# A change to a kernel

A Trainium2 kernel in raw Bass. Each change is traced through the code before it is run; then its result is given, and at the end why.

## The inputs

From the reference program:

~~~python
D_MODEL = 1024
BATCH = 1
SEQ = 256
DEPTH = 4
HEAD_DIM = 128
N_HEADS = D_MODEL // HEAD_DIM
N_DIFF_HEADS = D_MODEL // (2 * HEAD_DIM)
D_FF = 2816
ROPE_THETA = 500000.0
ROT_DIM = HEAD_DIM // 4
Q_BLOCK = 128
N_MIXERS = 3
EPS = 1e-6
NEG = -1e30
SB_NEG = -1e4
N_SB = (DEPTH + 2) // 3
N_DIFF = (DEPTH + 1) // 3
N_FOX = DEPTH // 3
kernel_name = "hybrid_sb_diff_fox_macaron"
F32 = jnp.float32
_drawn_inputs = setup_inputs
def setup_inputs(seed: int = 0) -> dict:
    key = jax.random.key(seed)
    ks = jax.random.split(key, 13)
    D, F = D_MODEL, D_FF
    x = jax.random.normal(ks[0], (BATCH, SEQ, D), F32)
    norm_g = 1.0 + 0.02 * jax.random.normal(ks[1], (DEPTH, 3, D), F32)
    final_g = 1.0 + 0.02 * jax.random.normal(ks[2], (D,), F32)
    ffn_w_gate = jax.random.normal(ks[3], (DEPTH, 2, D, F), F32) * D ** -0.5
    ffn_w_up = jax.random.normal(ks[4], (DEPTH, 2, D, F), F32) * D ** -0.5
    ffn_w_down = jax.random.normal(ks[5], (DEPTH, 2, F, D), F32) * F ** -0.5
    w_qkv = jax.random.normal(ks[6], (DEPTH, D, 3 * D), F32) * D ** -0.5
    w_o = jax.random.normal(ks[7], (DEPTH, D, D), F32) * D ** -0.5
    diff_lambda = 0.1 * jax.random.normal(ks[8], (N_DIFF, 4, HEAD_DIM), F32)
    diff_subln_g = 1.0 + 0.02 * jax.random.normal(ks[9], (N_DIFF, 2 * HEAD_DIM), F32)
    fox_w_f = jax.random.normal(ks[10], (N_FOX, D, N_HEADS), F32) * 0.5 * D ** -0.5
    fox_b_f = 2.0 + 0.1 * jax.random.normal(ks[11], (N_FOX, N_HEADS), F32)
    return {"x": x, "norm_g": norm_g, "final_g": final_g,
            "ffn_w_gate": ffn_w_gate, "ffn_w_up": ffn_w_up, "ffn_w_down": ffn_w_down,
            "w_qkv": w_qkv, "w_o": w_o,
            "diff_lambda": diff_lambda, "diff_subln_g": diff_subln_g,
            "fox_w_f": fox_w_f, "fox_b_f": fox_b_f}
def setup_inputs(seed=0):
    import zlib
    import numpy as np
    out = dict(_drawn_inputs(seed))
    spreads = {}
    factors = {'final_g': 7.805, 'diff_subln_g': 14.876, 'fox_b_f': 31.064, 'fox_w_f': 8.0}
    for name, (base, spread) in spreads.items():
        noise = np.random.default_rng([zlib.crc32(name.encode()), seed]).standard_normal(out[name].shape)
        drawn = base * np.exp(spread * noise) if base else spread * noise
        out[name] = __import__('jax').numpy.asarray(drawn.astype(out[name].dtype))
    for name, factor in factors.items():
        out[name] = (out[name] * factor).astype(out[name].dtype)
    return out
~~~

## The kernel

This version passes the check below. Parts that the changes do not touch are left out, as marked.

~~~python
import math
from contextlib import ExitStack
import numpy as np
import concourse.bass as bass
from concourse import mybir
F32 = mybir.dt.float32
F32R = mybir.dt.float32r
ALU = mybir.AluOpType
ACT = mybir.ActivationFunctionType
AX_X = mybir.AxisListType.X
P = 128
D, T, FF, DEPTH = 1024, 256, 2816, 4
HD = 128
DT = D // P
TB = T // P
COLS = 256
CHUNK = DT * COLS
HALF = CHUNK // 2
# ... lines 19 to 24 left out
PAIRS = D // COLS
# ... lines 26 to 43 left out
TRI = T + P
# ... lines 45 to 49 left out
C_ONES, C_IDENT, C_LATER, C_CUM = 0, 128, 256, 384
C_STRICT_T, C_CAUSAL, C_COS, C_SIN = 640, 1024, 1408, 1664
C_END = 1920
# ... lines 53 to 72 left out
def constants():
# ... lines 74 to 78 left out
    c[:, C_CUM:C_CUM + P] = a[:, None] <= a[None, :]
    c[:, C_CUM + P:C_CUM + 2 * P] = 1.0
# ... lines 81 to 92 left out
def phases():
    out, chunk, ffn = [], 0, 0
    for layer in range(DEPTH):
        for part in range(3):
            att = part == 1
            out.append((layer, 3 * layer + part, chunk, att, layer if att else ffn))
# ... lines 99 to 102 left out
def plan():
    uses, loads, users, places = [], [], [], {}
    for layer, n, c0, att, no in phases():
        order = ATT_ORDER if att else FFN_ORDER
        for w, (what, j) in enumerate(order, c0):
# ... lines 108 to 129 left out
def trunk(nc, stream, x_in, gains, consts, lam_in, subln_in, wf_in, bf_in, final_in, out):
    with ExitStack() as ctx:
        def sb(name, shape, dt=F32):
            return ctx.enter_context(nc.sbuf_tensor(name, shape, dt))
        def sem(name):
            return ctx.enter_context(nc.semaphore(name))
# ... lines 136 to 141 left out
        xn = sb("xn", [P, DT, 2, T], F32R)
        raw = sb("raw", [P, RAW, CHUNK])
        w_hi = sb("w_hi", [P, RING, CHUNK], F32R)
        w_lo = sb("w_lo", [P, RING, CHUNK], F32R)
        x = sb("x", [P, TB, D])
        with ExitStack() as extra_ctx:
            extra = extra_ctx.enter_context(nc.sbuf_tensor("extra", [P, 2, CHUNK], F32))
        xg = sb("xg", [P, 2, DT, T], F32R)
        m_hi = sb("m_hi", [P, 4, T], F32R)
        m_lo = sb("m_lo", [P, 4, T], F32R)
# ... lines 152 to 154 left out
        scratch = sb("scratch", [P, 4, 2 * TRI])
        wide = sb("wide", [P, DT, TRI])
        pair_h = sb("pair_h", [P, COLS])
        idle_in = pair_h[:, 0:P]
        with ExitStack() as cst_ctx:
            cst_r = cst_ctx.enter_context(nc.sbuf_tensor("cst_r", [P, C_END], F32R))
        cst = sb("cst", [P, C_END])
        gain = sb("gain", [P, NORMS, DT])
        r_row = sb("r_row", [P, T])
        sums = sb("sums", [P, 2, TB])
        final_gain = sb("final_gain", [P, D])
        mean = sb("mean", [P, TB])
        r_col = sb("r_col", [P, TB])
        half_neg = sb("half_neg", [P, TB])
        mean_apart = sb("mean_apart", [P, TB])
        r_apart = sb("r_apart", [P, TB])
        warm = sb("warm", [P, 1])
        row_max = sb("row_max", [P, 2, TB])
        neg_max = sb("neg_max", [P, 2, TB])
        row_sum = sb("row_sum", [P, 2, TB])
        row_inv = sb("row_inv", [P, 2, TB])
        lam_q = sb("lam_q", [P, 4])
        lam_p = sb("lam_p", [P, 2])
        lam_e = sb("lam_e", [P, 2])
        lam = sb("lam", [P, 2])
        subln = sb("subln", [P, 2])
        subln_s = sb("subln_s", [P, 2])
        wf = sb("wf", [P, DT, 8])
        wf_hi = sb("wf_hi", [P, DT, 8], F32R)
# ... lines 184 to 189 stand in the diff
        raw_loaded = [sem(f"raw_loaded{i}") for i in range(RAW)]
        ones_loaded = sem("ones_loaded")
        ident_loaded, const_loaded, gain_loaded = sem("ident_loaded"), sem("const_loaded"), sem("gain_loaded")
        x_loaded = sem("x_loaded0"), sem("x_loaded1")
        hi_ready = sem("hi_ready")
        lo_ready = sem("lo_ready")
        top_used = sem("top_used")
        acc_ready = sem("acc_ready")
        x_updated = sem("x_updated")
        turned_psum, turned_ready = sem("turned_psum"), sem("turned_ready")
        xg_hi_ready, xg_ready = sem("xg_hi_ready"), sem("xg_ready")
        squares_ready = sem("squares_ready")
        mean_ready, r_col_ready = sem("mean_ready"), sem("r_col_ready")
        r_diag_ready, r_row_psum, r_row_ready = sem("r_diag_ready"), sem("r_row_psum"), sem("r_row_ready")
        gu_psum = sem("gu_psum")
        b22_loaded, form_ready = sem("b22_loaded"), sem("form_ready")
        token_sums_ready, token_hi_ready, token_lo_ready = (
            sem("token_sums_ready"), sem("token_hi_ready"), sem("token_lo_ready"))
        part_psum, part_copied, pair_sums_ready = sem("part_psum"), sem("part_copied"), sem("pair_sums_ready")
        pair_silu_ready, pair_h_ready = sem("pair_silu_ready"), sem("pair_h_ready")
        normed_ready, xn_hi_ready, xn_ready = sem("normed_ready"), sem("xn_hi_ready"), sem("xn_ready")
        gate_rest_ready, gate_ready, own_silu_ready = sem("gate_rest_ready"), sem("gate_ready"), sem("own_silu_ready")
        up_rest_ready, up_ready, own_h_ready = sem("up_rest_ready"), sem("up_ready"), sem("own_h_ready")
        silu_ready, h_ready, h_psum = sem("silu_ready"), sem("h_ready"), sem("h_psum")
        h_hi_ready, h_split = sem("h_hi_ready"), sem("h_split")
        down_used = sem("down_used")
        out_used = sem("out_used")
        v_psum, v_ready = sem("v_psum"), sem("v_ready")
        qk_psum, qk_ready = sem("qk_psum"), sem("qk_ready")
        rope_in = sem("rope_in")
        scores_psum = sem("scores_psum")
# ... lines 221 to 227 stand in the diff
        pv_psum = sem("pv_psum")
        raw_half_loaded, hi_half_ready, lo_half_ready = sem("raw_half_loaded"), sem("hi_half_ready"), sem("lo_half_ready")
        osq_ready, ovar_psum, ovar_ready, or_ready, on_ready = (
            sem("osq_ready"), sem("ovar_psum"), sem("ovar_ready"), sem("or_ready"), sem("on_ready"))
        mix_hi_ready, mix_ready = sem("mix_hi_ready"), sem("mix_ready")
# ... lines 233 to 240 stand in the diff
        y_ready, stored = sem("y_ready"), sem("stored")
        last_gained_ready, last_ready = sem("last_gained_ready"), sem("last_ready")
        ones = cst[:, C_ONES:C_ONES + P]
# ... lines 244 to 249 stand in the diff
        sin = cst[0:ROT, C_SIN:C_SIN + T]
        xg_hi, xg_lo = xg[:, 0], xg[:, 1]
        wide_flat = wide[:].rearrange("p a b -> p (a b)")
        squares = [wide_flat[:, (BANKS + i) * HALF_D:(BANKS + i + 1) * HALF_D] for i in range(2)]
        attn = work[:, 2:4, 0:TRI]
        last_gained = wide_flat[:, 0:HALF_D]
        s_a, s_b, s_c = (scratch[:, i, :].rearrange("p (h c) -> p h c", h=2) for i in range(3))
        s_c_lo, s_c_hi = (scratch_r[:, i, :].rearrange("p (h c) -> p h c", h=2) for i in (1, 3))
        head_out = scratch[:, 3, 0:2 * T]
        silu_sb = [scratch[:, 2, tb * COLS:(tb + 1) * COLS] for tb in range(TB)]
        xn_hi, xn_lo = xn[:, :, 0, :], xn[:, :, 1, :]
# ... lines 261 to 267 stand in the diff
        def raw_at(place):
            return raw[:, place, :] if place < RAW else extra[:, place - RAW, :]
        def token_sum(i):
            return wide_flat[:, i * HALF_D:(i + 1) * HALF_D]
        S1, S2, S3, S4 = 1, 0, 4, 2
        def token_hi(i):
            if i in (S1, S2):
                at = 0 if i == S1 else 2
                return scratch_r[:, at:at + 2, 2 * T:2 * TRI]
            at = 5 if i == S3 else 3
            return wide_r[:, at * HALF_D:(at + 1) * HALF_D]
        def token_part(i, k):
            at = 0 if i == S1 else 2 if i == S2 else 5 if i == S3 else 3
            if i in (S1, S2):
                hi = scratch_r[:, at + k // 2, 2 * T + k % 2 * P:2 * T + (k % 2 + 1) * P]
            else:
                hi = wide_r[:, at * HALF_D + k * P:at * HALF_D + (k + 1) * P]
            return hi, wide_r[:, i * HALF_D + k * P:i * HALF_D + (k + 1) * P]
        def proj(w, c):
            return w[:, c % RING, :].rearrange("p (k n) -> p k n", k=DT)
        def down(w, c):
# ... lines 289 to 295 left out
        def xg_part(part, bank):
            return part[:, bank // TB * FIRST_KS:(bank // TB + 1) * FIRST_KS, bank % TB * P:(bank % TB + 1) * P]
# ... lines 298 to 329 left out
        def _(sp):
            def load(i):
                place, free = LOADS[i][4:]
                if free is not None:
# ... lines 334 to 350 left out
            for i, bank in enumerate(banks_of(NORMS - 1)):
# ... lines 352 to 378 left out
        def _(act):
# ... lines 380 to 384 left out
            def hi(c):
# ... lines 386 to 391 left out
                nc.scalar.activation(w_hi[:, c % RING, :], raw_at(place), ACT.Copy).then_inc(hi_ready, 1)
            def first_hi(half):
                if half == 0:
                    act.wait_ge(raw_half_loaded, 16)
                    nc.scalar.activation(w_hi[:, 0, 0:HALF], raw[:, 0, 0:HALF], ACT.Copy).then_inc(hi_half_ready, 1)
                else:
                    act.wait_ge(raw_loaded[0], 16)
                    nc.scalar.activation(w_hi[:, 0, HALF:], raw[:, 0, HALF:], ACT.Copy).then_inc(hi_ready, 1)
# ... lines 400 to 404 left out
            def ffn(layer, n, c0, _, f):
                split_to(c0 + (4 if n else 3))
                def hidden_hi(s, bank):
                    u = f * UNITS + s
                    act.wait_ge(h_psum, f * len(HIDDEN) + HIDDEN.index(s) + 1)
                    nc.scalar.activation(m_hi[:, u % 2 * 2:u % 2 * 2 + 2, :], halves(bank), ACT.Copy).then_inc(h_hi_ready, 1)
                def normed_hi(bank):
                    act.wait_ge(normed_ready, BANKS * f + bank + 1)
                    nc.scalar.activation(xg_part(xn_hi, bank), turned_gained(bank), ACT.Copy).then_inc(xn_hi_ready, 1)
                def token_sums_hi():
                    for i, which in enumerate((S3, S1, S2, S4)):
                        act.wait_ge(token_sums_ready, BANKS * f + i + 1)
                        source = halves(token_sum(which)) if which in (S1, S2) else token_sum(which)
                        nc.scalar.activation(token_hi(which), source, ACT.Copy).then_inc(token_hi_ready, 1)
# ... lines 419 to 434 left out
                def own_step_of(s):
# ... lines 436 to 443 left out
                    nc.scalar.activation(gate_rest, own_bank(0)[:, :, T:2 * T], ACT.Copy).then_inc(gate_rest_ready, 1)
# ... lines 445 to 452 left out
                    nc.scalar.activation(up_rest, own_bank(1)[:, :, T:2 * T], ACT.Copy).then_inc(up_rest_ready, 1)
# ... lines 454 to 456 left out
                    nc.scalar.activation(m_hi[:, u % 2 * 2:u % 2 * 2 + 2, :], up_sb, ACT.Copy).then_inc(h_hi_ready, 1)
                    if after or ahead:
                        split_to(g + 7)
                def pair_step(s):
                    p, q = f * len(SEVEN) + SEVEN.index(s), c0 + FFN_ORDER.index(("b11", s))
                    def copied(part, bank, place):
                        act.wait_ge(part_psum, len(PARTS) * p + part)
                        nc.scalar.activation(place, work[:, bank, :], ACT.Copy).then_inc(part_copied, 1)
# ... lines 465 to 486 left out
                        pair_step(s)
                split_to(c0 + FFN_CHUNKS + 2)
            def attention(layer, n, c0, _, kind):
                first = layer * PAIRS
                kind = KINDS[layer]
                def values(j):
                    split_to(c0 + ATT_ORDER.index(("v", j)) + 3)
                    act.wait_ge(v_psum, first + j + 1)
                    if j == 0:
                        act.wait_ge(r_col_ready, n + 1)
                    half, tb = j // TB, j % TB
                    nc.scalar.activation(v[:, tb, half * HALF_D:(half + 1) * HALF_D], work[:, V_BANK[j], :],
                                         ACT.Identity, scale=r_col[:, tb:tb + 1]).then_inc(v_ready, 1)
                act.preload_act_table_set("natural_log_exp_and_others")
                values(0)
                values(1)
                if layer == 0:
                    act.wait_ge(lam_psum, 1)
                    nc.scalar.activation(lam_e[:], work[:, 3, 0:2], ACT.Exp).then_inc(lam_exp, 1)
                if layer == 0:
# ... lines 507 to 512 stand in the diff
                    own_step()
                    nc.scalar.activation(fg[:, 1], fg[:, 1], ACT.Exp, scale=-1.0).then_inc(act_step, 1)
                    own_step()
                    nc.scalar.activation(fg[:, 2], fg[:, 1], ACT.Ln, bias=1.0).then_inc(f_ln, 1)
                values(2)
                values(3)
                def weights(b):
                    if kind == STICK:
                        act.wait_ge(logw_ready, KINDS[:layer].count(STICK) * PAIRS + b - first + 1)
                        nc.scalar.activation(w_t[:], s_b, ACT.Exp).then_inc(w_ready, 1)
                    else:
                        maps = 1 if kind == DIFF else 2
                        act.wait_ge(mixed_psum, b + 1)
                        nc.scalar.activation(w_t[:, 0:maps], attn[:, 0:maps], ACT.Copy).then_inc(w_ready, 1)
                def mix(b):
                    act.wait_ge(pv_psum, b + 1)
                    slot = 2 * (b % 2)
                    if kind != DIFF:
                        nc.scalar.activation(m_hi[:, slot:slot + 2, :], halves(work[:, 0, :]),
                                             ACT.Copy).then_inc(mix_hi_ready, 1)
                        return
                    if b == first + PAIRS - 1:
# ... lines 535 to 539 left out
                        nc.scalar.activation(scratch[:, 2, 0:2 * T], work[:, 0, :], ACT.Square).then_inc(osq_ready, 1)
                        return
                    nc.scalar.activation(head_out, work[:, 0, :], ACT.Copy)
                    nc.scalar.activation(scratch[:, 2, 0:2 * T], work[:, 0, :], ACT.Square).then_inc(osq_ready, 1)
                def sub_norm(b):
                    act.wait_ge(ovar_ready, b - first + 1)
                    nc.scalar.activation(scratch[:, 2, 0:T], scratch[:, 2, 0:T], ACT.Ln).then_inc(act_step, 1)
                    own_step()
                    nc.scalar.activation(scratch[:, 2, 0:T], scratch[:, 2, 0:T], ACT.Exp, scale=-0.5).then_inc(or_ready, 1)
# ... lines 549 to 555 left out
                def exponentials(a):
                    act.wait_ge(scores_ready, a + 1)
                    if kind == STICK:
# ... lines 559 to 563 left out
                        act.wait_ge(stick_ready, KINDS[:layer].count(STICK) * PAIRS + a - first + 1)
                        nc.scalar.activation(s_c_hi, s_c, ACT.Copy).then_inc(stick_hi_ready, 1)
                    else:
                        for h in range(2):
                            for tb, cols in enumerate(ROWS):
# ... lines 569 to 597 left out
            def gained_hi(n, bank):
                act.wait_ge(turned_ready, BANKS * n + bank + 1)
                nc.scalar.activation(xg_part(xg_hi, bank), turned_gained(bank), ACT.Copy).then_inc(xg_hi_ready, 1)
# ... lines 601 to 628 left out
            for half in range(2):
                part = slice(half * HALF, (half + 1) * HALF)
                act.dma_start(raw[:, 0, part], stream[0, :, part]).then_inc(raw_loaded[0] if half else raw_half_loaded, 16)
# ... lines 632 to 638 left out
        def _(dve):
            split = [0]
            own = [0]
            def done(ins):
                own[0] += 1
                ins.then_inc(dve_step, 1)
                dve.wait_ge(dve_step, own[0])
            def lo(c):
                place = USES[c][3]
                dve.wait_ge(hi_ready, c + 1)
                nc.vector.tensor_tensor(w_lo[:, c % RING, :], raw_at(place), w_hi[:, c % RING, :].bitcast(F32),
                                        ALU.subtract).then_inc(lo_ready, 1)
            def form(what, q):
                no, j = USES[q][1:3]
                p = no * len(SEVEN) + SEVEN.index(j)
                place = {part: USES[q + PAIR_ORDER.index(part)][3] for part in PAIR_ORDER}
                b11, b12, b21, b22 = (raw_at(place[part]) for part in ("b11", "t3", "b21", "b22"))
                if what == "t1":
# ... lines 657 to 659 left out
                    ins = nc.vector.tensor_tensor(raw_at(SUMS), b12, b11, ALU.subtract)
                elif what == "t3":
                    dve.wait_ge(b22_loaded, 16 * (p + 1))
                    ins = nc.vector.tensor_tensor(b12, b22, b12, ALU.subtract)
# ... lines 664 to 667 left out
                else:
                    dve.wait_ge(lo_ready, q + PAIR_ORDER.index("t2") + 1)
                    ins = nc.vector.tensor_tensor(raw_at(SUMS), b21, raw_at(SUMS), ALU.subtract)
                ins.then_inc(form_ready, 1)
            def first_lo(half):
                if half == 0:
                    dve.wait_ge(hi_half_ready, 1)
                    nc.vector.tensor_tensor(w_lo[:, 0, 0:HALF], raw[:, 0, 0:HALF], w_hi[:, 0, 0:HALF].bitcast(F32),
                                            ALU.subtract).then_inc(lo_half_ready, 1)
                else:
                    dve.wait_ge(hi_ready, 1)
                    nc.vector.tensor_tensor(w_lo[:, 0, HALF:], raw[:, 0, HALF:], w_hi[:, 0, HALF:].bitcast(F32),
                                            ALU.subtract).then_inc(lo_ready, 1)
# ... lines 681 to 689 left out
            def norm_diag(n):
                dve.wait_ge(r_col_ready, n + 1)
                for tb in range(TB):
                    ins = nc.vector.tensor_scalar(r_diag[:, tb * P:(tb + 1) * P], ident, r_col[:, tb:tb + 1], None,
                                                  ALU.mult)
# ... lines 695 to 698 left out
            def ffn(layer, n, c0, _, f):
# ... lines 700 to 704 left out
                def hidden_lo(s, bank):
                    u = f * UNITS + s
                    dve.wait_ge(h_hi_ready, u + 1)
                    nc.vector.tensor_tensor(m_lo[:, u % 2 * 2:u % 2 * 2 + 2, :], halves(bank),
                                            m_hi[:, u % 2 * 2:u % 2 * 2 + 2, :].bitcast(F32),
                                            ALU.subtract).then_inc(h_split, 1)
                def normed(bank):
                    row = r_row[:, bank % TB * P:(bank % TB + 1) * P]
                    nc.vector.tensor_tensor(turned_gained(bank), turned_gained(bank),
                                            row.unsqueeze(1).broadcast_to([P, FIRST_KS, P]),
                                            ALU.mult).then_inc(normed_ready, 1)
                def normed_lo(bank):
                    dve.wait_ge(xn_hi_ready, BANKS * f + bank + 1)
                    nc.vector.tensor_tensor(xg_part(xn_lo, bank), turned_gained(bank), xg_part(xn_hi, bank).bitcast(F32),
                                            ALU.subtract).then_inc(xn_ready, 1)
                def token_sums():
                    nc.vector.tensor_tensor(token_sum(S3), token_sum(0), token_sum(1), ALU.subtract).then_inc(token_sums_ready, 1)
                    nc.vector.tensor_tensor(token_sum(S1), token_sum(1), token_sum(3), ALU.add).then_inc(token_sums_ready, 1)
                    dve.wait_ge(token_sums_ready, BANKS * f + 2)
                    nc.vector.tensor_tensor(token_sum(S2), token_sum(S1), token_sum(0), ALU.subtract).then_inc(token_sums_ready, 1)
                    dve.wait_ge(token_sums_ready, BANKS * f + 3)
                    nc.vector.tensor_tensor(token_sum(S4), token_sum(2), token_sum(S2), ALU.subtract).then_inc(token_sums_ready, 1)
                def token_sums_lo():
                    for i, which in enumerate((S3, S1, S2, S4)):
# ... lines 729 to 732 left out
                        nc.vector.tensor_tensor(low, value, high.bitcast(F32), ALU.subtract).then_inc(token_lo_ready, 1)
                def turned_step(s):
# ... lines 735 to 747 left out
                    for tb in range(TB):
                        dve.wait_ge(silu_ready, (f * TURNED + s) * TB + tb + 1)
                        nc.vector.scalar_tensor_tensor(out=h_sb[s][tb], in0=unit_bank(s, tb)[:, COLS:2 * COLS],
                                                       scalar=r_col[:, tb:tb + 1], in1=silu_sb[tb], op0=ALU.mult,
                                                       op1=ALU.mult).then_inc(h_ready, 1)
# ... lines 753 to 755 left out
                def own_step_of(s):
# ... lines 757 to 777 left out
                    nc.vector.tensor_tensor(up_sb, up_sb, gate_sb, ALU.mult).then_inc(own_h_ready, 1)
# ... lines 779 to 781 left out
                    nc.vector.tensor_tensor(m_lo[:, u % 2 * 2:u % 2 * 2 + 2, :], up_sb,
                                            m_hi[:, u % 2 * 2:u % 2 * 2 + 2, :].bitcast(F32),
                                            ALU.subtract).then_inc(h_split, 1)
# ... lines 785 to 791 left out
                def pair_step(s):
                    p, q = f * len(SEVEN) + SEVEN.index(s), c0 + FFN_ORDER.index(("b11", s))
                    def part(i):
# ... lines 795 to 797 left out
                    def hidden_of(i, place):
                        dve.wait_ge(pair_silu_ready, 4 * p + i)
                        nc.vector.tensor_tensor(place[:, 0:COLS], place[:, 0:COLS], place[:, COLS:2 * COLS],
                                                ALU.mult).then_inc(pair_h_ready, 1)
                    dve.wait_ge(part_copied, 2 * p + 1)
                    part(3)
# ... lines 804 to 806 left out
                    nc.vector.tensor_tensor(pair_h[:], work[:, 0, COLS:2 * COLS], pair_h[:], ALU.mult).then_inc(pair_h_ready, 1)
                    part(5)
# ... lines 809 to 815 left out
                    part(6)
                    summed(first_part, work[:, 1, :], first_part)
                    hidden_of(3, first_part)
                    part(7)
# ... lines 820 to 832 left out
            def attention(layer, n, c0, _, kind):
# ... lines 834 to 841 left out
                norm_row(n)
                split_to(c0 + 4)
                if layer == 0:
                    lp = lam_q[:].rearrange("p (a b) -> p a b", b=2)
                    nc.vector.tensor_tensor(lam_p[:], lp[:, :, 0], lp[:, :, 1], ALU.mult).then_inc(lam_in_ready, 1)
                if layer == 0:
                    dve.wait_ge(wf_hi_ready, 1)
                    nc.vector.tensor_tensor(wf_lo[:], wf[:], wf_hi[:].bitcast(F32), ALU.subtract).then_inc(wf_ready, 1)
                if kind == DIFF:
                    nc.vector.tensor_scalar(subln_s[:], subln[:], 1.0 - LAM_INIT, None, ALU.mult)
                    dve.wait_ge(lam_exp, 1)
                    done(nc.vector.tensor_tensor(lam[:, 0:1], lam_e[:, 0:1], lam_e[:, 1:2], ALU.subtract))
                    done(nc.vector.tensor_scalar(lam[:, 1:2], lam[:, 0:1], LAM_INIT, None, ALU.add))
                if kind == FOX:
                    dve.wait_ge(f_psum, 1)
                    for tb in range(TB):
                        ins = nc.vector.scalar_tensor_tensor(
                            out=fg[:, 0, tb, :], in0=work[:, 1, tb * 8:(tb + 1) * 8], scalar=r_col[:, tb:tb + 1],
                            in1=bf[:], op0=ALU.mult, op1=ALU.add)
                    ins.then_inc(f_ready, 1)
                    dve.wait_ge(f_ln, 1)
# ... lines 863 to 877 stand in the diff
                        for h in range(2):
                            bank = work[:, 1 if pair % 2 else 3, h * T:(h + 1) * T]
                            head = 2 * pair + h
                            nc.vector.tensor_tensor(wide[:, head, 0:P], causal[:, 0:P], bank[:, 0:P], ALU.subtract)
                            ins = nc.vector.tensor_tensor(wide[:, head, P:TRI], causal[:, P:TRI], bank, ALU.subtract)
                        ins.then_inc(bias_ready, 1)
                    dve.wait_ge(bias_ready, PAIRS)
                def scale_qk(dst, bank, count, scale):
                    dve.wait_ge(qk_psum, count)
                    nc.vector.scalar_tensor_tensor(out=dst[:], in0=halves(work[:, bank, :]), scalar=scale,
                                                   in1=both(r_row[:]), op0=ALU.mult,
                                                   op1=ALU.mult).then_inc(rope_in if kind == DIFF else qk_ready, 1)
                def rotate(dst, k):
                    turned = wide[0:ROT, 0:2, 0:T]
                    dve.wait_ge(rope_in, k)
                    done(nc.vector.stream_shuffle(turned, dst[0:ROT], HALVES_SWAPPED))
                    nc.vector.tensor_tensor(dst[0:ROT], dst[0:ROT], both(cos), ALU.mult)
                    done(nc.vector.tensor_tensor(turned, turned, both(sin), ALU.mult))
                    nc.vector.tensor_tensor(dst[0:ROT], dst[0:ROT], turned, ALU.add).then_inc(qk_ready, 1)
                def log_weights(b):
                    dve.wait_ge(mixed_psum, b + 1)
                    nc.vector.tensor_tensor(s_b, s_a, attn, ALU.subtract).then_inc(logw_ready, 1)
                def mix(b):
                    slot = 2 * (b % 2)
                    dve.wait_ge(mix_hi_ready, b + 1)
                    nc.vector.tensor_tensor(m_lo[:, slot:slot + 2, :], halves(work[:, 0, :]),
                                            m_hi[:, slot:slot + 2, :].bitcast(F32),
                                            ALU.subtract).then_inc(mix_ready, 1)
                def sub_norm_mean(b):
                    dve.wait_ge(ovar_psum, b - first + 1)
                    nc.vector.tensor_scalar(scratch[:, 2, 0:T], work[:, 3, 0:T], 1.0 / COLS, EPS, ALU.mult,
                                            ALU.add).then_inc(ovar_ready, 1)
                def sub_norm(b):
                    dve.wait_ge(or_ready, b - first + 1)
                    nc.vector.tensor_tensor(halves(head_out), halves(head_out), both(scratch[:, 2, 0:T]),
                                            ALU.mult).then_inc(on_ready, 1)
                def sub_norm_split(b):
                    slot = 2 * (b % 2)
                    dve.wait_ge(mix_hi_ready, b + 1)
                    for h in range(2):
                        ins = nc.vector.scalar_tensor_tensor(
                            out=m_lo[:, slot + h, :], in0=head_out[:, h * T:(h + 1) * T],
                            scalar=subln_s[:, h:h + 1], in1=m_hi[:, slot + h, :].bitcast(F32),
                            op0=ALU.mult, op1=ALU.subtract)
                    ins.then_inc(mix_ready, 1)
                def apart_split(b):
                    slot = 2 * (b % 2)
                    dve.wait_ge(mix_hi_ready, b + 1)
                    for h in range(2):
                        ins = nc.vector.scalar_tensor_tensor(
                            out=m_lo[:, slot + h, :], in0=work[:, 0, h * T:(h + 1) * T],
                            scalar=subln_s[:, h:h + 1], in1=m_hi[:, slot + h, :].bitcast(F32),
                            op0=ALU.mult, op1=ALU.subtract)
                    ins.then_inc(mix_ready, 1)
                def apart_mean():
                    dve.wait_ge(ovar_psum, PAIRS)
                    nc.vector.tensor_scalar(mean_apart[:], work[:, 3, 0:TB], 1.0 / COLS, EPS, ALU.mult,
# ... lines 935 to 941 left out
                def mask(a):
# ... lines 943 to 947 left out
                    if kind == DIFF:
                        done(nc.vector.tensor_tensor(s_a, attn, both(causal), ALU.add))
                    else:
                        for h in range(2):
                            for tb, cols in enumerate(ROWS):
                                ins = nc.vector.scalar_tensor_tensor(
                                    out=s_a[:, h, cols], in0=attn[:, h, cols], scalar=cum_col[:, tb, 2 * j + h:2 * j + h + 1],
                                    in1=wide[:, 2 * j + h, cols], op0=ALU.add, op1=ALU.add)
                        done(ins)
                    for tb, cols in enumerate(ROWS):
                        ins = nc.vector.tensor_reduce(row_max[:, :, tb], s_a[:, :, cols], AX_X, ALU.max)
                    done(ins)
                    nc.vector.tensor_scalar(neg_max[:], row_max[:], -1.0, None, ALU.mult).then_inc(scores_ready, 1)
                def normalise(a):
                    dve.wait_ge(exp_ready, a + 1)
                    if kind == STICK:
                        nc.vector.scalar_tensor_tensor(out=s_c, in0=s_a, scalar=0.0, in1=s_c, op0=ALU.max,
                                                       op1=ALU.add).then_inc(stick_ready, 1)
                        dve.wait_ge(stick_hi_ready, KINDS[:layer].count(STICK) * PAIRS + a - first + 1)
                        nc.vector.tensor_tensor(s_c_lo, s_c, s_c_hi.bitcast(F32), ALU.subtract).then_inc(mix_in, 1)
                        return
                    done(nc.vector.reciprocal(row_inv[:], row_sum[:]))
                    if kind == FOX:
                        for h in range(2):
                            for tb, cols in enumerate(ROWS):
                                ins = nc.vector.tensor_scalar(s_a[:, h, cols], s_b[:, h, cols],
                                                              row_inv[:, h, tb:tb + 1], None, ALU.mult)
                        ins.then_inc(mix_in, 1)
                        return
                    for tb, cols in enumerate(ROWS):
                        ins = nc.vector.tensor_scalar(s_a[:, 1, cols], s_b[:, 1, cols], row_inv[:, 1, tb:tb + 1],
                                                      lam[:, 1:2], ALU.mult, ALU.mult)
                    done(ins)
                    for tb, cols in enumerate(ROWS):
                        ins = nc.vector.scalar_tensor_tensor(
                            out=s_a[:, 0, cols], in0=s_b[:, 0, cols], scalar=row_inv[:, 0, tb:tb + 1],
                            in1=s_a[:, 1, cols], op0=ALU.mult, op1=ALU.subtract)
# ... lines 985 to 1039 left out
            def update(n, i, scale):
                bank = banks_of(n)[i]
                dve.wait_ge(acc_ready, BANKS * (n - 1) + i + 1)
                if n == 3 * KINDS.index(DIFF) + 2:
                    dve.wait_ge(r_apart_ready, 1)
                    dve.wait_ge(x_early, i + 1)
                    nc.vector.scalar_tensor_tensor(out=x_part(bank), in0=work[:, APART[i], :],
                                                   scalar=r_apart[:, bank % TB:bank % TB + 1], in1=x_part(bank),
                                                   op0=ALU.mult, op1=ALU.add).then_inc(x_updated, 1)
                    return
                nc.vector.scalar_tensor_tensor(out=x_part(bank), in0=acc[:, bank, :], scalar=scale, in1=x_part(bank),
                                               op0=ALU.mult, op1=ALU.add).then_inc(x_updated, 1)
            def gained(n, bank):
                by_row = gain[:, n, bank // TB * FIRST_KS:(bank // TB + 1) * FIRST_KS]
                dve.wait_ge(turned_psum, BANKS * n + bank + 1)
                nc.vector.tensor_tensor(turned_gained(bank), turned(bank),
                                        by_row.unsqueeze(2).broadcast_to([P, FIRST_KS, P]),
                                        ALU.mult).then_inc(turned_ready, 1)
            def gained_lo(n, bank):
                dve.wait_ge(xg_hi_ready, BANKS * n + bank + 1)
                nc.vector.tensor_tensor(xg_part(xg_lo, bank), turned_gained(bank), xg_part(xg_hi, bank).bitcast(F32),
                                        ALU.subtract).then_inc(xg_ready, 1)
# ... lines 1062 to 1104 left out
            def final_output(tb, half):
                dve.wait_ge(r_col_ready, NORMS + tb)
                part = x_part(TB * half + tb)
                nc.vector.scalar_tensor_tensor(out=part, in0=part, scalar=r_col[:, tb:tb + 1],
                                               in1=final_gain[:, half * HALF_D:(half + 1) * HALF_D],
                                               op0=ALU.mult, op1=ALU.mult).then_inc(y_ready, 1)
            def final_gained():
                dve.wait_ge(x_updated, BANKS * (NORMS - 1))
                nc.vector.tensor_tensor(last_gained, x_part(3), final_gain[:, HALF_D:], ALU.mult).then_inc(last_gained_ready, 1)
# ... lines 1114 to 1119 left out
        def _(pe):
            def product(dst, a_hi, a_lo, b_hi, b_lo, start, stop, skip=False):
                nc.tensor.matmul(dst, a_hi, b_hi, start=start, stop=False, skip_group_check=skip)
                nc.tensor.matmul(dst, a_hi, b_lo, start=False, stop=False, skip_group_check=skip)
                return nc.tensor.matmul(dst, a_lo, b_hi, start=False, stop=stop, skip_group_check=skip)
            def project(dst, c, col, between=None):
                for k in range(DT):
                    if between is not None and k == DT // 2:
                        between()
                    ins = product(dst, proj(w_hi, c)[:, k, col:col + P], proj(w_lo, c)[:, k, col:col + P],
                                  xg_hi[:, k, :], xg_lo[:, k, :], start=k == 0, stop=k == DT - 1)
                return ins
            def contract_bank(c, slot, bank, first, last, dst=None):
                dst = acc[:, bank, :] if dst is None else dst
                tokens = slice(bank % TB * P, (bank % TB + 1) * P)
                cols = slice(bank // TB * HALF_D, (bank // TB + 1) * HALF_D)
                for t in range(2):
                    ins = product(dst, m_hi[:, slot + t, tokens], m_lo[:, slot + t, tokens],
# ... lines 1138 to 1144 left out
            def contract_last(c, slot, n):
                for i, bank in enumerate(banks_of(n)):
# ... lines 1147 to 1157 left out
            def norm_row(n):
                pe.wait_ge(r_diag_ready, n + 1)
                nc.tensor.matmul(acc[:, 1, 0:T], ones, r_diag[:], start=True, stop=True).then_inc(r_row_psum, 1)
            def ffn(layer, n, c0, _, f):
# ... lines 1162 to 1222 left out
                def own_gate_up(pair, c):
                    for t in range(2):
                        bank, cols = work[:, 2 * pair + t, :], slice(t * P, (t + 1) * P)
                        for k in range(DT):
                            hi, lo = proj(w_hi, c)[:, k, cols], proj(w_lo, c)[:, k, cols]
                            if k:
                                nc.tensor.matmul(bank[:, 0:T], lo, xn_hi[:, k, :], start=False, stop=False,
                                                 skip_group_check=True)
                            ins = nc.tensor.matmul(bank, hi, xn[:, k].rearrange("p h t -> p (h t)"), start=k == 0, stop=k == DT - 1,
                                                   skip_group_check=True)
                            if k == 0:
                                nc.tensor.matmul(bank[:, 0:T], lo, xn_hi[:, k, :], start=False, stop=False,
                                                 skip_group_check=True)
# ... lines 1236 to 1240 left out
                def quarter(bank, part, c, first, last):
                    pe.wait_ge(lo_ready, c + 1)
                    for k in range(FIRST_KS):
                        a_hi, a_lo = part(k)
# ... lines 1245 to 1353 left out
            def attention(layer, n, c0, _, kind):
# ... lines 1355 to 1358 left out
                def values(js):
# ... lines 1360 to 1362 left out
                    for part in range(2):
                        c = c0 + ATT_ORDER.index(("v", 2 * half + part))
                        pe.wait_ge(lo_ready, c + 1)
                        for j in js:
                            tokens = slice(j % TB * P, (j % TB + 1) * P)
                            if half == 0:
                                pe.wait_ge(xg_ready, BANKS * n + TB * part + j + 1)
                            for k in range(part * FIRST_KS, (part + 1) * FIRST_KS):
                                ins = product(work[:, V_BANK[j], :], xg_hi[:, k, tokens], xg_lo[:, k, tokens],
                                              wide_chunk(w_hi, c)[:, k % FIRST_KS, :],
                                              wide_chunk(w_lo, c)[:, k % FIRST_KS, :], start=k == 0, stop=k == DT - 1)
                                if kind == FOX and half == 0:
                                    forget_logit(j, k)
                            if part:
                                ins.then_inc(v_psum, 1)
                            elif j == 0:
                                turn_part(n, 3)
                def lambda_sums():
                    pe.wait_ge(lam_in_ready, 1)
                    nc.tensor.matmul(work[:, 3, 0:2], ones, lam_p[:], start=True, stop=True).then_inc(lam_psum, 1)
                def forget_logit(tb, k):
                    tokens = slice(tb * P, (tb + 1) * P)
                    ins = product(work[:, 1, tb * 8:(tb + 1) * 8], xg_hi[:, k, tokens], xg_lo[:, k, tokens],
                                  wf_hi[:, k, :], wf_lo[:, k, :], start=k == 0, stop=k == DT - 1, skip=True)
                    if tb == TB - 1 and k == DT - 1:
                        ins.then_inc(f_psum, 1)
                def head_projection(c, bank, h, between=None):
                    pe.wait_ge(lo_ready, c + 1)
                    ins = project(work[:, bank, h * T:(h + 1) * T], c, h * P, between)
                    if h:
                        ins.then_inc(qk_psum, 1)
                def forget_cums():
                    pe.wait_ge(logf_ready, 1)
                    nc.tensor.matmul(work[:, 3, 0:8], cum[:, 0:P], fg[:, 3, 0, :], start=True, stop=True)
                    nc.tensor.matmul(work[:, 3, 8:16], ones, fg[:, 3, 0, :], start=True, stop=False)
# ... lines 1398 to 1404 stand in the diff
                        if pair >= 2:
# ... lines 1406 to 1414 stand in the diff
                    for h in range(2):
                        if kind == DIFF and h and a > first:
                            pe.wait_ge(ovar_ready, a - first)
                        q, k, bank = q_t[:, h, :], k_t[:, h, :], work[:, 2 + h, :]
                        if kind == STICK:
                            nc.tensor.matmul(bank[:, 0:T], k[:, 0:P], q, start=True, stop=True)
                            ins = nc.tensor.matmul(bank[:, T:TRI], k[:, P:T], q[:, P:T], start=True, stop=True)
                        else:
                            nc.tensor.matmul(bank[:, 0:P], q[:, 0:P], k[:, 0:P], start=True, stop=True)
                            ins = nc.tensor.matmul(bank[:, P:TRI], q[:, P:T], k, start=True, stop=True)
                    ins.then_inc(scores_psum, 1)
                def mixed(b):
                    if b == 0:
                        pe.wait_ge(later_ready, 1)
                    pe.wait_ge(mix_in, b + 1)
                    for h in range(1 if kind == DIFF else 2):
                        bank = work[:, 2 + h, :]
                        if kind == STICK:
                            nc.tensor.matmul(bank[:, 0:TRI], later, s_c_hi[:, h, :], start=True, stop=False,
                                             skip_group_check=True)
                            nc.tensor.matmul(bank[:, 0:TRI], later, s_c_lo[:, h, :], start=False, stop=True,
                                             skip_group_check=True)
                            ins = nc.tensor.matmul(bank[:, P:T], ones, s_c[:, h, T:TRI], start=False, stop=True,
                                                   skip_group_check=True)
# ... lines 1439 to 1442 left out
                def weighted_values(b):
                    pe.wait_ge(w_ready, b + 1)
                    for h in range(2):
# ... lines 1446 to 1448 left out
                        ins = nc.tensor.matmul(bank[:, P:T], v[:, 1, cols], w[:, T:TRI], start=False, stop=True,
                                               skip_group_check=True)
                    ins.then_inc(pv_psum, 1)
                def output_squares(j):
                    pe.wait_ge(osq_ready, j)
                    nc.tensor.matmul(work[:, 3, 0:T], ones, scratch[:, 2, 0:T], start=True, stop=False)
                    nc.tensor.matmul(work[:, 3, 0:T], ones, scratch[:, 2, T:2 * T], start=False,
# ... lines 1456 to 1472 left out
                def apart_squares():
                    pe.wait_ge(osq_ready, PAIRS)
                    for tb in range(TB):
                        for h in range(2):
                            at = h * T + tb * P
                            ins = nc.tensor.matmul(work[:, 3, tb:tb + 1], scratch[:, 2, at:at + P], ones[:, 0:1],
# ... lines 1479 to 1494 left out
                for j in range(PAIRS):
# ... lines 1496 to 1509 left out
                    if kind == FOX and j == 1:
                        pe.wait_ge(bias_ready, PAIRS)
# ... lines 1512 to 1523 left out
                    if j == 0:
# ... lines 1525 to 1529 left out
                        if kind == FOX:
                            forget_bias((2, 3))
                            pe.wait_ge(bias_ready, 3)
# ... lines 1533 to 1570 left out
def kernel(x, norm_g, final_g, ffn_w_gate, ffn_w_up, ffn_w_down, w_qkv, w_o,
# ... lines 1572 to 1584 left out
    for what, layer, part, j, _, _ in LOADS:
        if part == 1:
# ... lines 1587 to 1591 left out
        g, u_, d = (w[layer, part // 2] for w in (gate, up, down_w))
# ... lines 1593 to 1600 left out
    for c, chunk in enumerate(chunks):
# ... lines 1602 to 1604 left out
    arrays = {
# ... lines 1606 to 1612 left out
        "bf": np.ascontiguousarray(np.broadcast_to(np.asarray(fox_b_f)[0], (P, 8))),
        "final_gain": np.ascontiguousarray(np.broadcast_to(np.asarray(final_g), (P, D))),
# ... lines 1615 to 1621 left out
~~~

## The check

Each version is built for the chip and then run in the instruction-level simulator with its race detector on. The run must end, and the outputs must be finite and agree with the reference within bounds. A version can fail by a data race, a semaphore race, a deadlock, NaN or inf, wrong values, a read of memory that it has not written, or a refusal by the build. The simulator fills memory that was never written with NaN and refuses most reads of bytes that still belong to an earlier tile.

## Change 1, to the kernel above

~~~diff
--- before.py
+++ after.py
@@ -184,6 +184,8 @@
         wf_lo = sb("wf_lo", [P, DT, 8], F32R)
         bf = sb("bf", [P, 8])
         fg = sb("fg", [P, 4, TB, 8])
+        fg_hi = sb("fg_hi", [P, TB, 8], F32R)
+        fg_lo = sb("fg_lo", [P, TB, 8], F32R)
         cum_col = sb("cum_col", [P, TB, 8])
         acc = ctx.enter_context(nc.psum_tensor("acc", [P, 4, 512], F32))
         work = ctx.enter_context(nc.psum_tensor("work", [P, 4, 512], F32))
@@ -221,7 +223,7 @@
         scores_ready = sem("scores_ready")
         exp_ready = sem("exp_ready")
         mix_in = sem("mix_in")
-        later_ready, stick_ready, stick_hi_ready = sem("later_ready"), sem("stick_ready"), sem("stick_hi_ready")
+        later_ready, cum_ready, stick_ready, stick_hi_ready = sem("later_ready"), sem("cum_ready"), sem("stick_ready"), sem("stick_hi_ready")
         mixed_psum = sem("mixed_psum")
         logw_ready = sem("logw_ready")
         w_ready = sem("w_ready")
@@ -233,8 +235,8 @@
         lam_in_ready, lam_psum, lam_exp, lam_ready = sem("lam_prod"), sem("lam_psum"), sem("lam_exp"), sem("lam_ready")
         wf_hi_ready, wf_ready = sem("wf_hi_ready"), sem("wf_ready")
         f_psum, f_ready, f_ln, logf_ready = sem("f_psum"), sem("f_ready"), sem("f_ln"), sem("logf_ready")
-        cum_psum, lf_wide_ready, bias_psum, bias_ready = (
-            sem("cum_psum"), sem("lf_wide_ready"), sem("bias_psum"), sem("bias_ready"))
+        cum_psum, logf_split, cum_col_ready, bias_psum, bias_ready = (
+            sem("cum_psum"), sem("logf_split"), sem("cum_col_ready"), sem("bias_psum"), sem("bias_ready"))
         const_ready, idle_ready = sem("const_ready"), sem("idle_ready")
         dve_step, act_step = sem("dve_step"), sem("act_step")
         acc_early, x_early, r_apart_ready = sem("acc_early"), sem("x_early"), sem("r_apart_ready")
@@ -244,6 +246,7 @@
         ident = cst[:, C_IDENT:C_IDENT + P]
         later = cst_r[:, C_LATER:C_LATER + P]
         cum = cst[:, C_CUM:C_CUM + 2 * P]
+        cum_r = cst_r[:, C_CUM:C_CUM + 2 * P]
         strict_t = cst[:, C_STRICT_T:C_STRICT_T + TRI]
         causal = cst[:, C_CAUSAL:C_CAUSAL + TRI]
         cos = cst[0:ROT, C_COS:C_COS + T]
@@ -261,7 +264,6 @@
         gate_rest, up_rest, gate_sb, up_sb = (scratch[:, i, 0:2 * T].rearrange("p (h t) -> p h t", h=2) for i in range(4))
         first_part, second_part, first_sum, second_sum = (scratch[:, i, 0:2 * T] for i in range(4))
         h_sb = [[scratch[:, i, tb * COLS:(tb + 1) * COLS] for tb in range(TB)] for i in range(2)]
-        lf_wide = scratch[:].rearrange("p a b -> p (a b)")[:, 0:8 * T].rearrange("p (h b n) -> p h b n", h=8, b=TB)
         both = lambda a: a.unsqueeze(1).broadcast_to([a.shape[0], 2, a.shape[1]])
         flat = lambda a: a.rearrange("p a b -> p (a b)")
         halves = lambda ap: ap.rearrange("p (h t) -> p h t", h=2)
@@ -507,6 +509,7 @@
                     act.wait_ge(const_loaded, 16 * CONSTS)
                     nc.scalar.activation(wf_hi[:], wf[:], ACT.Copy).then_inc(wf_hi_ready, 1)
                     nc.scalar.activation(later, cst[:, C_LATER:C_LATER + P], ACT.Copy).then_inc(later_ready, 1)
+                    nc.scalar.activation(cum_r, cum, ACT.Copy).then_inc(cum_ready, 1)
                 if kind == FOX:
                     act.wait_ge(f_ready, 1)
                     nc.scalar.activation(fg[:, 1], fg[:, 0], ACT.Abs).then_inc(act_step, 1)
@@ -863,15 +866,13 @@
                     nc.vector.scalar_tensor_tensor(out=flat(fg[:, 3]), in0=flat(fg[:, 0]), scalar=0.0,
                                                    in1=flat(fg[:, 2]), op0=ALU.min,
                                                    op1=ALU.subtract).then_inc(logf_ready, 1)
+                    dve.wait_ge(logf_ready, 1)
+                    done(nc.vector.tensor_copy(fg_hi[:], fg[:, 3]))
+                    nc.vector.tensor_tensor(fg_lo[:], fg[:, 3], fg_hi[:].bitcast(F32), ALU.subtract).then_inc(logf_split, 1)
                 dve.wait_ge(r_row_ready, n + 1)
                 def forget_cums():
                     dve.wait_ge(cum_psum, 1)
-                    nc.vector.tensor_copy(flat(cum_col[:]), work[:, 3, 0:2 * 8])
-                    for head in range(2 * PAIRS):
-                        for tb in range(TB):
-                            ins = nc.vector.tensor_scalar(lf_wide[:, head, tb, :], ones, fg[:, 3, tb, head:head + 1],
-                                                          None, ALU.mult)
-                    ins.then_inc(lf_wide_ready, 1)
+                    nc.vector.tensor_copy(flat(cum_col[:]), work[:, 3, 0:2 * 8]).then_inc(cum_col_ready, 1)
                 def forget_bias():
                     for pair in range(PAIRS):
                         dve.wait_ge(bias_psum, pair + 1)
@@ -1398,7 +1399,9 @@
                     nc.tensor.matmul(work[:, 3, 8:16], cum[:, 0:P], fg[:, 3, 1, :], start=False,
                                      stop=True).then_inc(cum_psum, 1)
                 def forget_bias(pairs):
-                    pe.wait_ge(lf_wide_ready, 1)
+                    pe.wait_ge(cum_ready, 1)
+                    pe.wait_ge(logf_split, 1)
+                    pe.wait_ge(cum_col_ready, 1)
                     for pair in pairs:
                         if pair == 1:
                             pe.wait_ge(qk_ready, 2 * first + 2)
@@ -1406,9 +1409,11 @@
                             pe.wait_ge(bias_ready, pair - 1)
                         for h in range(2):
                             bank, head = work[:, 1 if pair % 2 else 3, h * T:(h + 1) * T], 2 * pair + h
-                            nc.tensor.matmul(bank, lf_wide[:, head, 0, :], cum, start=True, stop=True)
-                            ins = nc.tensor.matmul(bank[:, P:T], lf_wide[:, head, 1, :], cum[:, 0:P], start=False,
-                                                   stop=True, skip_group_check=True)
+                            for tb, dst in enumerate((bank, bank[:, P:T])):
+                                for part in (fg_hi, fg_lo):
+                                    wide_one = part[:, tb, head:head + 1].broadcast_to([P, P])
+                                    ins = nc.tensor.matmul(dst, wide_one, cum_r[:, 0:T - tb * P], start=not tb and part is fg_hi,
+                                                           stop=tb == 1 and part is fg_lo, skip_group_check=True)
                         ins.then_inc(bias_psum, 1)
                 def scores(a):
                     pe.wait_ge(qk_ready, 2 * a + 2)
~~~

### Trace

1. The hunks in order.
- Buffers: `fg_hi` and `fg_lo`, each [P, 2, 8] F32R, 64 bytes per partition.
- Semaphores: `cum_ready`, `logf_split` and `cum_col_ready` are added; `lf_wide_ready` goes.
- Views: `cum_r` is columns 384 to 640 of `cst_r`; the view `lf_wide` over `scratch` goes.
- ACT: in layer 0, an activation Copy writes `cum_r` from `cum`.
- DVE: a split of `fg[:, 3]` into hi and lo; the 16 `lf_wide` writes go and the `cum_col` copy carries its own increment.
- PE: `forget_bias` has three waits, and four F32R matmuls per head replace two fp32 ones, on banks 3 and 1.

2. What bytes does `cum_r` name? `cst_r` is entered in `cst_ctx`, which closes before `cst = sb("cst", [P, C_END])`. The two have the same size, 1920 * 4 = 7680 bytes, so `cst` takes the bytes `cst_r` gave back. The Copy therefore rounds `cum` in place, as `later` is rounded from `cst[:, C_LATER:...]`. Input and output elements coincide one for one, with the same width. By `constants()`, the values are `a[:, None] <= a[None, :]` and 1.0, all 0 or 1, which rounding keeps. The fp32 `cum[:, 0:P]` in `forget_cums` still reads the same numbers.

3. Is the source loaded before the Copy? `act.wait_ge(const_loaded, 16 * CONSTS)` stands above it in the same `if layer == 0:` body and asks for the full count of the constant DMAs. The DMA page requires precisely the full 16 per transfer. The loads are in omitted lines, but the neighbouring `later` Copy relies on that count for columns 256 to 384 of the same tensor.

4. Can some engine read columns 384 to 640 while ACT rewrites them? The printed readers of `cum` are PE's `forget_cums` and `forget_bias`, both in the FOX layer. `ones`, `ident`, `causal`, `cos`, `sin` and `strict_t` lie in other columns: 0, 128, 1024, 1408, 1664 and 640 onwards. `forget_cums` waits only `logf_ready`. That increment comes from DVE after `dve.wait_ge(f_ln, 1)`, and `f_ln` is incremented by an ACT Ln in the FOX layer, long after the layer 0 Copy. ACT is strict FIFO by the Trainium skill's TensorE page, and there are `own_step()` waits on ACT between. The order therefore holds through ACT, then DVE, then PE. `forget_bias` has `cum_ready` directly as well.

5. DVE split. `scalar_tensor_tensor(... out=flat(fg[:, 3]) ...)` increments `logf_ready` to 1. Next comes `dve.wait_ge(logf_ready, 1)`, so the same-engine read after write that the VectorE page warns about is covered. `done(nc.vector.tensor_copy(fg_hi[:], fg[:, 3]))` increments `dve_step` and waits for its running count `own[0]`. The subtract then reads a finished `fg_hi`. Shapes: `fg[:, 3]` is [P, 2, 8] on both sides. F32R as a VectorE output also occurs in `w_lo` and `m_lo`; for a plain rounding copy the write conversion does what ACT's Copy does for `w_hi`. Even if the split kept different bits in hi, lo is formed from the stored hi through `.bitcast(F32)`.

6. Is the split inside the FOX branch? The statement in the context above, which holds `in1=flat(fg[:, 2]), op0=ALU.min`, starts at that indentation, and the new lines match it. One FOX layer exists (DEPTH // 3 = 1), so every threshold of 1 is met by one increment only: `cum_ready` by ACT once, `logf_split` once, and `cum_col_ready` once if `forget_cums` is called once. Its call is in omitted lines; it formerly drove `lf_wide_ready` from the same place.

7. What did the removed block protect? `lf_wide_ready` told PE three things: that bank 3 columns 0:16 had been copied out, that the scratch data existed, and that DVE was past its `fg` work. Bank 3 is now covered by `cum_col_ready`, attached to the very `tensor_copy` that reads `work[:, 3, 0:2 * 8]`. The data is covered by `logf_split`. Bank 1, written for pair 1, was read by DVE at `in0=work[:, 1, tb * 8:(tb + 1) * 8]`. That read precedes `f_ready`, and so `logf_split`; the qk use of bank 1 is closed by `pe.wait_ge(qk_ready, 2 * first + 2)`. With the scratch writes gone, no reader of `scratch` loses data among the printed lines.

8. Could the new waits cycle? DVE performs the split before `dve.wait_ge(r_row_ready, n + 1)`, and needs only `f_ln`. `cum_col_ready` needs `cum_psum`, which PE gives in `forget_cums` after `logf_ready`. PE's wait in `forget_bias` stands where `lf_wide_ready` stood, and that needed the same `cum_psum`. `cum_ready` comes from layer 0. No new edge points backwards.

9. PE by hand, pair 0, bank 3. For h=0, `bank` is columns 0:256.
- tb=0, hi: `cum_r[:, 0:256]`, start is `not 0 and True` = True, stop False.
- tb=0, lo: 256 columns, start False, so it adds.
- tb=1, hi: destination `bank[:, P:T]`, 128 columns, `cum_r[:, 0:128]`, start False.
- tb=1, lo: the same, stop True.

For h=1 the columns are 256:512, and its start clears the bank's bits but not the data. Head 0's group is complete, so its sums survive. Pair 1 uses bank 1 with heads 2 and 3. Pair 2 returns to bank 3 after `bias_ready` 1; pair 3 to bank 1 after `bias_ready` 2, with heads 6 and 7 reaching index 7 of 8.

10. Arithmetic: each output row is the sum over s of lf[s] * cum[s, t]. For t below 128 only block 0 with s <= t counts. For t from 128, all of block 0 (columns of 1.0) counts, plus block 1 with s <= t - 128. This equals the old pair. The missing lo of `cum` is zero since `cum` holds 0 and 1. Bounded inputs and the hi/lo sum keep close to fp32.

11. Columns 0:128 now receive no matmul with stop=True. Does that matter? The PSUM page says `last_mm` has no observable effect, and `skip_group_check=True` is on all four. The values and bits are unaffected. Whether the builder could still object is not stated by the Trainium skill, though the group check is explicitly off.

12. Operand legality. `part[:, tb, head:head + 1].broadcast_to([P, P])` keeps dim 0 as the partition dim and gives a step of 0 over 128 columns, an ordinary free pattern; K=128, M=128. Both operands are F32R, written as F32R by ACT or DVE. The output is fp32 PSUM, at most 256 columns in one bank. No rule in the Trainium skill forbids a zero-step stationary operand; it does not state one as measured either. This is a residual risk, not a finding.

13. Space and semaphores: 128 bytes more per partition and two more semaphores net. RAW and RING are not printed, so no total can be formed.

14. Weighing: no fault appears. The riskiest new access is the PE write of bank 3 against the DVE read of the cumulative sums, closed by `.then_inc(cum_col_ready, 1)` with `pe.wait_ge(cum_col_ready, 1)`. Next is the zero-step F32R stationary operand reading `fg_lo`, ordered by `logf_split`. If something fails, a refusal of that operand is likeliest. The forecast is a pass.

Verdict before the run: it passes the check (chance of passing: 85 in 100).

### Result

The version read memory that it had not written, or went out of bounds.

~~~text
RuntimeError: Attempt to read data for sbuf tensor cst (id: 26) accessed memory that's potentially conflicting with
  - cst_r (line 160, 
~~~

## Trying a fix

The message, cut after line 160, names a read through `cst` that meets bytes of `cst_r`. `cst_ctx` closes before `cst` is entered, so both tensors hold the same 7680 bytes. The new ACT Copy writes columns 384 to 640 through `cst_r` in layer 0; from then on those bytes belong to `cst_r`. In the FOX layer `forget_cums` still reads columns 384 to 512 through `cst`, as `cum[:, 0:P]`, twice. The line that set it off is the Copy into `cum_r`. `later` escapes, since its printed readers all use `cst_r`. A repair can read the rounded bytes through their owner. An fp32 view of `cum_r` in both matmuls does so, needs no second buffer and keeps the values of 0 and 1. No other printed line reads those columns through `cst` after the Copy.

~~~diff
--- before.py
+++ after.py
@@ -1395,7 +1395,8 @@
                 def forget_cums():
                     pe.wait_ge(logf_ready, 1)
-                    nc.tensor.matmul(work[:, 3, 0:8], cum[:, 0:P], fg[:, 3, 0, :], start=True, stop=True)
+                    pe.wait_ge(cum_ready, 1)
+                    nc.tensor.matmul(work[:, 3, 0:8], cum_r[:, 0:P].bitcast(F32), fg[:, 3, 0, :], start=True, stop=True)
                     nc.tensor.matmul(work[:, 3, 8:16], ones, fg[:, 3, 0, :], start=True, stop=False)
-                    nc.tensor.matmul(work[:, 3, 8:16], cum[:, 0:P], fg[:, 3, 1, :], start=False,
+                    nc.tensor.matmul(work[:, 3, 8:16], cum_r[:, 0:P].bitcast(F32), fg[:, 3, 1, :], start=False,
                                      stop=True).then_inc(cum_psum, 1)
                 def forget_bias(pairs):
~~~

After the Copy every printed read of columns 384 to 640 goes through `cst_r`, and the added wait on `cum_ready` orders the first of them directly behind the write. Layer 0 supplies that count, so the wait cannot cycle, and both operands stay fp32. No space or semaphore is added. What remains is a left-out reader of those columns through `cst`, or a fault in the F32R bias matmuls that the stop hid. Both seem unlikely. Chance of passing: 88 in 100.

The patched version passed the check.

The run confirms that no refusal remains once both reads use `cum_r`; it was a simulator run, not one on a chip. The view change quiets the check: the matmuls read the same bytes and values as before. `pe.wait_ge(cum_ready, 1)` in `forget_cums` was not tested apart from it, and adds order beside the path through `f_ln` and `logf_ready`. The change is kept whole, and the same wait in `forget_bias` is now likely redundant.

## Why change 1 failed

The deciding rule is that, in this check, most reads of bytes shared by two tensors, these matmul operands included, must go through the name that last wrote them. It is inferred from the message and from the check's text, which refuses most reads of bytes that still belong to an earlier tile. Before the change no printed line wrote columns 384 to 640 through `cst_r`, so `cum` was safe to read. By the code a chip would read the same bytes and values, so only the checker objects.

The trace in hindsight. Step 2 had the cause in hand. It found the shared bytes, then closed with "The fp32 `cum[:, 0:P]` in `forget_cums` still reads the same numbers". Step 4 listed that same reader and asked only whether it was ordered after the Copy. Neither asked under which name the bytes were last written.

The printed code pointed there: the view `later = cst_r[:, C_LATER:C_LATER + P]` serves the readers after its Copy, while the Copy's source is spelled `cst[:, C_LATER:C_LATER + P]`. `cum` was left in use under the old name.

Step 4 also placed the printed `cum` reads partly in `forget_bias`; after the change that function reads `cum_r`, so `forget_cums` is the only printed PE reader of `cum`. Step 14 ranked the wrong access as riskiest, and its likeliest failure, a refusal of the zero-step operand, did not occur: the patched version keeps that operand and passes. Steps 7, 9 and 10 hold: the bank 3 handover, the start flags and the sums agree with the code.

To carry over. When a change writes part of a tensor's bytes through a second tensor laid over them, list every later read of those bytes and check that each goes through the name that wrote them last; equal values and a sound order do not satisfy this check.
